# Three-branch gated token mixing, then a top-two routed expert FFN

A Trainium2 kernel in raw Bass, and a series of changes to it. Each change is traced through the code, then its result is given.

The sync queue streams 56 weight pairs. The scalar engine makes the high part of each pair and GpSimd the low part (`w_hi_ready`, `w_lo_ready`), and the tensor engine multiplies them in stages `PB` to `PW` into PSUM banks that the scalar and vector engines evacuate. Sums over the 1024 features in the mixing part go through matmuls with `ones`, counted by `stat`. The vector engine then builds the routing table `tab`, and GpSimd scatters the normalised tokens into `hs` by `pos`. A loop of `pairs` trips runs two 64-row items per trip through one expert each: load into `xg`, transpose, up, activation, down, store to `ys`. At the end GpSimd gathers two rows of `ys` per token, and semaphores order every step between queues.

## The inputs

The reference program's inputs, by name, type and shape:

~~~text
x: float32 [1, 512, 1024]
norm_mix: float32 [1, 1024]
w_in: float32 [1, 1024, 10240]
conv_a: float32 [1, 3, 1024]
w_a_out: float32 [1, 1024, 1024]
conv_b: float32 [1, 31, 1024]
ln_b_g: float32 [1, 1024]
ln_b_b: float32 [1, 1024]
w_b_out: float32 [1, 1024, 1024]
ln_c_g: float32 [1, 1024]
ln_c_b: float32 [1, 1024]
w_s: float32 [1, 8, 128, 128]
b_s: float32 [1, 8, 128]
w_c_out: float32 [1, 1024, 1024]
w_o: float32 [1, 1024, 1024]
norm_ffn: float32 [1, 1024]
w_group: float32 [1, 1024, 4]
b_group: float32 [1, 4]
w_router: float32 [1, 1024, 32]
b_router: float32 [1, 32]
w1: float32 [1, 32, 1024, 512]
w3: float32 [1, 32, 1024, 512]
w2: float32 [1, 32, 512, 1024]
norm_final: float32 [1024]
~~~

## The kernel

This version passes the check below. Parts that the changes do not touch are left out, as marked.

~~~python
from contextlib import ExitStack
import concourse.bass as bass
from concourse import mybir
F32 = mybir.dt.float32
F32R = mybir.dt.float32r
I32 = mybir.dt.int32
U32 = mybir.dt.uint32
ALU = mybir.AluOpType
ACT = mybir.ActivationFunctionType
AX = mybir.AxisListType
P = 128
D = 1024
T = 512
K = D // P
TT = T // P
TAPS_A, TAPS_B = 3, 31
PAD_A, PAD_B = TAPS_A // 2, TAPS_B // 2
G, EPG = 4, 8
E = G * EPG
FF = 512
SLOTS = 64
ITEMS = 2 * T // SLOTS + E
PAIRS_MIN = T // SLOTS
ITEMS_HS = ITEMS + 2
FILL_ROWS = P
FILLS = ITEMS_HS * SLOTS // FILL_ROWS
RMS_EPS, LN_EPS = 1e-6, 1e-5
BIG = 1e30
CREDIT = 2
PB, PC, PA1, PA2, PGA, PGC, PGB, PW, PEND = 0, 8, 16, 24, 28, 36, 44, 52, 56
C_ID, C_ONE, C_UP, C_THR, C_I32, C_I48, C_EVEN = 0, 128, 256, 384, 392, 424, 472
C_N = 496
V_CB, V_CA, V_GM, V_BG, V_BB, V_CG, V_CBI = 0, 31, 34, 35, 36, 37, 38
V_N = 39
def build(nc, xT, x, stream, params, wsT, bs, wr, rbias, gffn, gfin, w13, w2, consts, lower, out):
    with ExitStack() as ctx:
        def sem(name):
            return ctx.enter_context(nc.semaphore(name))
        KB = 1024
        base = (nc.sbuf_base + 63) // 64 * 64
        def at(name, shape, dt, offset):
            return nc.alloc_sbuf_tensor_at(name, shape, dt, offset=base + offset)
# ... lines 43 to 98 left out
        RT = R1 + 26 * KB + 256
# ... lines 100 to 102 left out
        def small_tile(name, shape, dt=F32):
            n = 4
            for s in shape[1:]:
                n *= s
            t = at(name, shape, dt, o[0])
            o[0] += (n + 31) // 32 * 32
            assert o[0] <= R2
            return t
# ... lines 111 to 123 left out
        def late_tile(name, shape, dt=F32):
            n = 4
            for s in shape[1:]:
                n *= s
            t = at(name, shape, dt, o2[0])
            o2[0] += (n + 31) // 32 * 32
            assert o2[0] <= R5 + 16 * KB
            return t
# ... lines 132 to 143 left out
        T_END, T_N, T_EXP = 0, E, E + 2
# ... lines 145 to 154 left out
        hs = nc.dram_tensor("hs", [ITEMS_HS * SLOTS, D], F32, kind="Internal").ap()
        ys = nc.dram_tensor("ys", [ITEMS_HS * SLOTS, D], F32, kind="Internal").ap()
        def bank(name, shape):
            return ctx.enter_context(nc.psum_tensor(name, shape, F32))
        mm = [[bank(f"mm{s}{j}", [P, T]) for j in range(2)] for s in range(2)]
        st = [bank(f"st{s}", [P, T]) for s in range(2)]
        tr = [bank(f"tr{s}", [P, TT, P]) for s in range(2)]
        px = [tr[s][:, :, :].rearrange("p a b -> p (a b)") for s in range(2)]
        names = """cst_ld par_ld x_ld tok_ld ws_ld g_ld fin_ld fill_done xsq_ready xsq_sum eps_set stat rms_root h_step
            h_ready h_hi_ready h_lo_ready w_hi_ready w_lo_ready mm_done b_free c_free a1_free a2_free ga_free gc_free
            gb_free w_free sig_ready ca_ready tap zb_conv vsum_done zsum_done v_centred v_sq v_sq_added
            z_centred z_sq z_sq_added v_root z_root v_step v_ready vt_ps vt_ready sp_ps sp_free sp_step zc_ready zc_hi_ready
            zc_lo_ready za_step za_ready za_hi_ready za_lo_ready z_root_inv zs_step zs_norm z_inv eup_ready fs_inv edge_set all_stored zs_sig zb_ready zb_hi_ready
            zb_lo_ready m_step m_ready m_hi_ready m_lo_ready o_copied o_tr x1_ready
            ss_ready rs_root rs_ready h2_ready h2_ps h2T_ready lg_ps r_step r_exp r_expd hot_ready cum_ps tab_ready
            pos_ready scattered x_done x_copied m13_done esig_ready eact_ready ea_ps ea_copied y_ps y_copied
            gathered fs_ready fs_root fs_step fin_ready out_done zero_set""".split()
        S = {n: sem(n) for n in names}
        raw_ld = [sem(f"raw_ld{s}") for s in range(2)]
# ... lines 174 to 180 left out
        def ot(m):
            return [sig[0], sig[1], tmp[0], tmp[1]][m % 4]
# ... lines 183 to 214 left out
        def _(pe):
            def tile(acc, s, j, hi, lo):
                for k in range(K):
                    nc.tensor.matmul(acc[:, :], w_hi[s][:, j, k, :], hi[:, k, :], start=(k == 0), stop=False)
                    nc.tensor.matmul(acc[:, :], w_hi[s][:, j, k, :], lo[:, k, :], start=False, stop=False)
                    last = nc.tensor.matmul(acc[:, :], w_lo[s][:, j, k, :], hi[:, k, :], start=False, stop=(k == K - 1))
                last.then_inc(S["mm_done"], 1)
            def pair(p, s, q, free, first, second, ready=None):
                pe.wait_ge(S["w_hi_ready"], p + 1)
                pe.wait_ge(S["w_lo_ready"], p + 1)
                pe.wait_ge(free, q + 1)
                tile(mm[s][0], s, 0, *first)
                if ready is not None:
                    pe.wait_ge(ready, K)
                tile(mm[s][1], s, 1, *second)
            def stage(base_pair, q0, pairs, free, first, second, ready=None):
                with pe.Fori(q0 // 2, (q0 + pairs) // 2) as i:
                    for s in range(2):
                        pair(2 * i + (base_pair + s), s, 2 * i + s, free, first, second, ready)
            h = (h_hi, h_lo)
            pe.wait_ge(S["cst_ld"], 16)
            pe.wait_ge(S["xsq_sum"], 3)
            nc.tensor.matmul(st[1][:, :], ones, xsq[:, 0, :], start=True, stop=True).then_inc(S["stat"], 1)
            pe.wait_ge(S["h_lo_ready"], K)
            pe.wait_ge(S["h_hi_ready"], K)
            pe.sem_inc(S["b_free"], CREDIT)
            stage(PB, 0, 8, S["b_free"], h, h)
            pe.wait_ge(S["b_free"], 8 + CREDIT)
            pe.sem_inc(S["c_free"], CREDIT)
            stage(PC, 0, 8, S["c_free"], h, h)
            pe.wait_ge(S["c_free"], 8 + CREDIT)
            pe.sem_inc(S["a1_free"], CREDIT)
            stage(PA1, 0, 8, S["a1_free"], h, h)
            pe.wait_ge(S["vsum_done"], K + 1)
            nc.tensor.matmul(st[0][:, :], ones, v_sum[:, :], start=True, stop=True).then_inc(S["stat"], 1)
            pe.wait_ge(S["a1_free"], 8 + CREDIT)
            pe.sem_inc(S["a2_free"], CREDIT)
            stage(PA2, 0, 4, S["a2_free"], h, h)
            pe.wait_ge(S["v_sq_added"], K - 1)
            nc.tensor.matmul(st[1][:, :], ones, sqv_sum[:, :], start=True, stop=True).then_inc(S["stat"], 1)
            pe.wait_ge(S["v_centred"], K)
            pe.wait_ge(S["zsum_done"], K + 1)
            nc.tensor.matmul(st[0][:, :], ones, z_sum[:, :], start=True, stop=True).then_inc(S["stat"], 1)
            pe.wait_ge(S["a2_free"], 4 + CREDIT)
            pe.sem_inc(S["ga_free"], CREDIT)
            stage(PGA, 0, 4, S["ga_free"], h, (za_hi, za_lo), S["za_lo_ready"])
            for m in range(K):
                pe.wait_ge(S["v_ready"], m + 1)
# ... lines 263 to 278 left out
            pe.wait_ge(S["v_root"], 1)
            nc.tensor.matmul(st[1][:, :], ones, sqz_sum[:, :], start=True, stop=True).then_inc(S["stat"], 1)
            pe.wait_ge(S["ga_free"], 8 + CREDIT)
            pe.sem_inc(S["gc_free"], CREDIT)
# ... lines 283 to 288 left out
            def out_transposes(m):
                pe.wait_ge(S["o_copied"], m + 1)
                if m >= 2:
                    pe.wait_ge(S["x1_ready"], m - 1)
                for n in range(TT):
                    last = nc.tensor.transpose(tr[m % 2][:, n, :], ot(m)[:, n * P:(n + 1) * P], ident)
                last.then_inc(S["o_tr"], 1)
# ... lines 296 to 325 left out
                nc.tensor.matmul(st[1][:, t * E:(t + 1) * E], upper, both[:, t, :], start=(t == 0), stop=True)
            for t in range(TT):
                last = nc.tensor.matmul(st[1][:, TT * E:(TT + 1) * E], ones, both[:, t, :],
                                        start=(t == 0), stop=(t == TT - 1))
            last.then_inc(S["cum_ps"], 1)
            pe.wait_ge(S["tab_ready"], 1)
            pairs = pe.value_load(tab[0:1, T_N:T_N + 1], min_val=PAIRS_MIN, max_val=ITEMS // 2)
            pe.sem_inc(S["m13_done"], 1)
            pe.sem_inc(S["y_ps"], 1)
            def rows_T(s):
                for k in range(K):
                    last = nc.tensor.transpose(px[s][:, k * SLOTS:(k + 1) * SLOTS], xg[s][:, k * P:(k + 1) * P],
                                               ident[0:SLOTS, 0:SLOTS])
                last.then_inc(S["x_done"], 1)
            def up(s, w):
                for k in range(K):
                    for j in range(2):
                        last = nc.tensor.matmul(mm[s][0][j * SLOTS:(j + 1) * SLOTS, :], xgT[s][:, k, :],
                                                ew13[w][:, k, j, :], start=(k == 0), stop=(k == K - 1))
                last.then_inc(S["m13_done"], 1)
            def down(s, w):
                for c in range(FF // P):
                    for j in range(2):
                        last = nc.tensor.matmul(mm[s][1][j * SLOTS:(j + 1) * SLOTS, :],
                                                eactT[s][:, c % 2, (c // 2) * SLOTS:(c // 2 + 1) * SLOTS],
                                                ew2[w][:, c, j * FF:(j + 1) * FF],
                                                start=(c == 0), stop=(c == FF // P - 1))
                last.then_inc(S["y_ps"], 1)
            pe.wait_ge(xg_ld[0], 16)
            rows_T(0)
            with pe.Fori(0, pairs) as i:
                for s in range(2):
                    n = 2 * i + s
                    e = pe.value_load(tab[0:1, ds(n + T_EXP, 1)], min_val=0, max_val=E - 1)
                    turn = pe.snap(e // 2 * 16 + 16)
                    odd = pe.snap(e % 2)
                    pe.wait_ge(xg_ld[1 - s], i * 16 + (16 if s == 0 else 32))
                    pe.wait_ge(S["x_copied"], n + 1)
                    with pe.If(odd == 0):
                        pe.wait_ge(w13_ld[0], turn)
                        up(s, 0)
                    with pe.Else():
                        pe.wait_ge(w13_ld[1], turn)
                        up(s, 1)
                    rows_T(1 - s)
                    pe.wait_ge(S["eact_ready"], n + 1)
                    for c in range(2):
                        last = nc.tensor.transpose(st[s][:, c * P:(c + 1) * P], eact[s][:, c * P:(c + 1) * P], ident)
                    last.then_inc(S["ea_ps"], 1)
                    pe.wait_ge(S["ea_copied"], n + 1)
                    with pe.If(odd == 0):
                        pe.wait_ge(w2_ld[0], turn)
                        down(s, 0)
                    with pe.Else():
                        pe.wait_ge(w2_ld[1], turn)
                        down(s, 1)
        @block.scalar
        def _(act):
            A = nc.scalar.activation
            def split(p, s, turn, done=None):
                if done is not None:
                    act.wait_ge(S["mm_done"], done)
                act.wait_ge(raw_ld[s], 16 * turn)
                A(w_hi[s][:, :, :, :], w_raw[s][:, :, :, :], ACT.Copy).then_inc(S["w_hi_ready"], 1)
            act.wait_ge(S["x_ld"], 16)
            for half in range(2):
# ... lines 392 to 395 left out
            act.wait_ge(S["eps_set"], 2)
            A(tmp[0][:, :], st[1][:, :], ACT.Sqrt, scale=1.0 / D, bias=eps_rms).then_inc(S["rms_root"], 1)
            for k in range(K):
                act.wait_ge(S["h_ready"], k + 1)
                A(h_hi[:, k, :], xt[:, k, :], ACT.Copy).then_inc(S["h_hi_ready"], 1)
            with act.Fori(0, 4) as i:
                for s in range(2):
# ... lines 403 to 432 left out
            act.wait_ge(S["stat"], 3)
            A(v_rstd, st[1][:, :], ACT.Sqrt, scale=1.0 / D, bias=eps_ln).then_inc(S["v_root"], 1)
            for m in range(K):
                act.wait_ge(S["z_centred"], m + 1)
                if m >= 3:
                    act.wait_ge(S["z_sq_added"], m - 2)
                A((sqz[m % 2] if m else sqz_sum)[:, :], zb[:, m, :], ACT.Square).then_inc(S["z_sq"], 1)
            def gate(p, s):
                act.wait_ge(S["mm_done"], 2 * p + 1)
                A(sig[s][:, :], mm[s][0][:, :], ACT.Sigmoid).then_inc(S["sig_ready"], 1)
            with act.Fori(0, 2) as i:
                for s in range(2):
# ... lines 445 to 447 left out
            for m in range(K):
                act.wait_ge(S["vt_ps"], m + 1)
                A(v[:, m, :], px[m % 2], ACT.Copy).then_inc(S["vt_ready"], 1)
            for m in range(K):
                act.wait_ge(S["zc_ready"], m + 1)
                A(zc_hi[:, m, :], u[:, m, :], ACT.Copy).then_inc(S["zc_hi_ready"], 1)
            with act.Fori(2, 4) as i:
                for s in range(2):
                    p = 2 * i + (PGA + s)
                    gate(p, s)
                    split(p, s, i + (PGA // 2 + 2), 2 * p + 2)
            act.wait_ge(S["stat"], 5)
            act.wait_ge(S["stat"], 4)
            A(z_rstd, st[1][:, :], ACT.Sqrt, scale=1.0 / D, bias=eps_ln).then_inc(S["z_root"], 1)
            with act.Fori(0, 4) as i:
                for s in range(2):
                    p, q = 2 * i + (PGC + s), 2 * i + s
                    act.wait_ge(S["zs_norm"], q + 1)
                    A(tmp[s][:, :], zb[:, ds(q, 1), :], ACT.Sigmoid,
                      scale=par[:, ds(q, 1), V_BG:V_BG + 1], bias=par[:, ds(q, 1), V_BB:V_BB + 1]).then_inc(S["zs_sig"], 1)
                    gate(p, s)
                    act.wait_ge(S["zb_ready"], q + 1)
                    A(zb_hi[:, ds(q, 1), :], zb[:, ds(q, 1), :], ACT.Copy).then_inc(S["zb_hi_ready"], 1)
                    split(p, s, i + (PGC // 2 + 2), 2 * p + 2)
            with act.Fori(0, 4) as i:
                for s in range(2):
                    p, q = 2 * i + (PGB + s), 2 * i + s
                    gate(p, s)
                    act.wait_ge(S["gb_free"], q + 1 + CREDIT)
                    A(m_hi[:, ds(q, 1), :], merged[:, ds(q, 1), :], ACT.Copy).then_inc(S["m_hi_ready"], 1)
                    split(p, s, i + (PGB // 2 + 2), 2 * p + 2)
            for q in range(4):
# ... lines 480 to 494 left out
            act.wait_ge(S["ss_ready"], TT)
            A(rstd, sum_sq, ACT.Sqrt, scale=1.0 / D, bias=eps_rms).then_inc(S["rs_root"], 1)
            for t in range(TT):
                for half in range(2):
                    act.wait_ge(S["h2_ps"], 2 * t + half + 1)
                    A(h2T[:, t, 4 * half:4 * half + 4, :].rearrange("p a b -> p (a b)"), mm[t % 2][half][:, :],
                      ACT.Copy).then_inc(S["h2T_ready"], 1)
            act.wait_ge(S["r_exp"], 1)
            A(gexp[:, :, :], gexp[:, :, :], ACT.Exp).then_inc(S["r_expd"], 1)
            act.wait_ge(S["r_exp"], 2)
            A(wgt[1][:, :], wgt[1][:, :], ACT.Exp).then_inc(S["r_expd"], 1)
            act.wait_ge(S["tab_ready"], 1)
            act.wait_ge(S["scattered"], 16 * 2 * TT)
            pairs = act.value_load(tab[0:1, T_N:T_N + 1], min_val=PAIRS_MIN, max_val=ITEMS // 2)
            def rows(s, n):
                act.wait_ge(S["x_done"], n + 1)
                A(xgT[s][:, :, :].rearrange("p a b -> p (a b)"), px[s], ACT.Copy).then_inc(S["x_copied"], 1)
            rows(0, 0)
            def item(s, n, stored):
                act.wait_ge(S["m13_done"], n + 2)
                A(esig[s][:, :], mm[s][0][:, 0:FF // 2], ACT.Sigmoid).then_inc(S["esig_ready"], 1)
                rows(1 - s, n + 1)
                act.wait_ge(S["ea_ps"], n + 1)
                A(eactT[s][:, :, :].rearrange("p a b -> p (a b)"), st[s][:, 0:2 * P], ACT.Copy).then_inc(S["ea_copied"], 1)
                if stored is not None:
                    act.wait_ge(y_st[s], stored)
                act.wait_ge(S["y_ps"], n + 2)
                A(ey[s][:, :], mm[s][1][:, :], ACT.Copy).then_inc(S["y_copied"], 1)
            for s in range(2):
                item(s, s, None)
            with act.Fori(1, pairs) as i:
                for s in range(2):
                    item(s, 2 * i + s, 32 * i)
            for t in range(TT):
                act.wait_ge(S["fs_ready"], t + 1)
                A(junk[:, :], x_tok[:, t, :], ACT.Square, accum_out=sum_sq[:, t:t + 1]).then_inc(S["ss_ready"], 1)
                act.wait_ge(S["ss_ready"], TT + t + 1)
                A(rstd[:, t:t + 1], sum_sq[:, t:t + 1], ACT.Sqrt, scale=1.0 / D, bias=eps_rms).then_inc(S["fs_root"], 1)
        @block.gpsimd
        def _(pool):
            TTo = nc.gpsimd.tensor_tensor
            nc.gpsimd.memset(zeros[:, :], 0.0).then_inc(S["zero_set"], 1)
            def split(p, s):
                pool.wait_ge(S["w_hi_ready"], p + 1)
                TTo(w_lo[s][:, :, :, :], w_raw[s][:, :, :, :], w_hi[s][:, :, :, :].bitcast(F32),
                    ALU.subtract).then_inc(S["w_lo_ready"], 1)
            for s in range(2):
                split(s, s)
            pool.wait_ge(S["zero_set"], 1)
            with pool.Fori(0, FILLS) as f:
                for slots in (hs, ys):
                    pool.dma_start(slots[ds(f * FILL_ROWS, FILL_ROWS), :], zeros[:, :]).then_inc(S["fill_done"], 16)
            def add(acc, x_ap, done, first):
                if first:
                    nc.gpsimd.tensor_copy(acc, x_ap).then_inc(done, 1)
                else:
                    TTo(acc, acc, x_ap, ALU.add).then_inc(done, 1)
            with pool.Fori(0, 4) as i:
                for s in range(2):
                    split(2 * i + (PB + 2 + s), s)
            nc.gpsimd.memset(v_sum[:, :], 0.0).then_inc(S["vsum_done"], 1)
            nc.gpsimd.memset(z_sum[:, :], 0.0).then_inc(S["zsum_done"], 1)
            with pool.Fori(0, 4) as i:
                for s in range(2):
                    q = 2 * i + s
                    pool.wait_ge(S["c_free"], q + 1 + CREDIT)
                    pool.wait_ge(S["vsum_done"], q + 1)
                    TTo(v_sum[:, :], v_sum[:, :], v[:, q, :], ALU.add).then_inc(S["vsum_done"], 1)
                    split(2 * i + (PC + 2 + s), s)
                pool.wait_ge(S["zb_conv"], i + 1)
                pool.wait_ge(S["zsum_done"], i + 1)
                TTo(z_sum[:, :], z_sum[:, :], zb[:, ds(i, 1), :], ALU.add).then_inc(S["zsum_done"], 1)
            with pool.Fori(0, 4) as i:
                for s in range(2):
                    split(2 * i + (PA1 + 2 + s), s)
                pool.wait_ge(S["zb_conv"], i + 5)
                pool.wait_ge(S["zsum_done"], i + 5)
                TTo(z_sum[:, :], z_sum[:, :], zb[:, ds(i + 4, 1), :], ALU.add).then_inc(S["zsum_done"], 1)
            pool.wait_ge(S["zsum_done"], K + 1)
            def squares(acc, ring, ready, added):
                for m in range(1, K):
                    pool.wait_ge(ready, m + 1)
                    if m >= 2:
                        pool.wait_ge(added, m - 1)
                    TTo(acc[:, :], acc[:, :], ring[m % 2][:, :], ALU.add).then_inc(added, 1)
            squares(sqv_sum, sqv, S["v_sq"], S["v_sq_added"])
            with pool.Fori(0, 2) as i:
                for s in range(2):
                    split(2 * i + (PA2 + 2 + s), s)
            pool.wait_ge(S["za_lo_ready"], K)
            pool.dma_start(ws_sb[:, :, :], wsT).then_inc(S["ws_ld"], 16)
            pool.dma_start(bs_sb[:, :, :].rearrange("p a b -> p (a b)"), bs.partition_broadcast(P)).then_inc(S["ws_ld"], 16)
            squares(sqz_sum, sqz, S["z_sq"], S["z_sq_added"])
            with pool.Fori(0, 4) as i:
                for s in range(2):
                    split(2 * i + (PGA + 2 + s), s)
            pool.wait_ge(S["sp_free"], K)
            pool.wait_ge(S["z_root"], 1)
            pool.dma_start(x_tok[:, :, :], x.rearrange("(t p) d -> p t d", p=P)).then_inc(S["tok_ld"], 16)
            with pool.Fori(0, (PEND - PGC) // 2 - 1) as i:
                for s in range(2):
                    split(2 * i + (PGC + 2 + s), s)
            pool.wait_ge(S["mm_done"], 2 * PW)
            pool.dma_start(gffn_sb[:, :], gffn.partition_broadcast(P)).then_inc(S["g_ld"], 16)
            pool.dma_start(lower_sb[:, :, :].rearrange("p a b -> p (a b)"), lower.partition_broadcast(P)).then_inc(S["g_ld"], 16)
            pool.dma_start(wr_sb[:, :, :], wr).then_inc(S["g_ld"], 16)
            pool.dma_start(rb_sb[:, :], rbias.partition_broadcast(P)).then_inc(S["g_ld"], 16)
            pool.wait_ge(S["fill_done"], 16 * 2 * FILLS)
            pool.wait_ge(S["pos_ready"], 1)
            pool.wait_ge(S["h2_ready"], TT)
            for k in range(2):
                for t in range(TT):
                    nc.gpsimd.indirect_dma_start(
                        hs[:, :], bass.IndirectOffsetOnAxis(ap=pos[:, k, t:t + 1], axis=0), h2[:, t, :], None,
                        bounds_check=ITEMS_HS * SLOTS - 1).then_inc(S["scattered"], 16)
            pool.wait_ge(S["scattered"], 16 * 2 * TT)
            pool.wait_ge(S["h2T_ready"], 2 * TT)
            pool.wait_ge(S["lg_ps"], 1)
            pool.dma_start(gfin_sb[:, :], gfin.partition_broadcast(P)).then_inc(S["fin_ld"], 16)
            pool.wait_ge(S["tab_ready"], 1)
            pairs = pool.value_load(tab[0:1, T_N:T_N + 1], min_val=PAIRS_MIN, max_val=ITEMS // 2)
            for s in range(2):
                pool.dma_start(xg[s][:, :], hs[s * SLOTS:(s + 1) * SLOTS, :]).then_inc(xg_ld[s], 16)
            with pool.Fori(0, pairs) as i:
                for s in range(2):
                    n = 2 * i + s
                    pool.wait_ge(S["x_done"], n + 1)
                    pool.dma_start(xg[s][:, :], hs[ds((n + 2) * SLOTS, SLOTS), :]).then_inc(xg_ld[s], 16)
                    pool.wait_ge(S["y_copied"], n + 1)
                    for j in range(2):
                        pool.dma_start(ys[ds(n * SLOTS, SLOTS), j * FF:(j + 1) * FF],
                                       ey[s][j * SLOTS:(j + 1) * SLOTS, :]).then_inc(y_st[s], 16)
            stored = pool.snap(pairs * 32)
            loaded = pool.snap(pairs * 16 + 16)
            for s in range(2):
                pool.wait_ge(y_st[s], stored)
                pool.wait_ge(xg_ld[s], loaded)
            pool.sem_inc(S["all_stored"], 1)
            pool.wait_ge(S["all_stored"], 1)
            for t in range(TT):
                for k in range(2):
                    nc.gpsimd.indirect_dma_start(
                        got[k][t][:, :], None, ys[:, :], bass.IndirectOffsetOnAxis(ap=pos[:, k, t:t + 1], axis=0),
                        bounds_check=ITEMS_HS * SLOTS - 1).then_inc(gathered[t], 16)
        @block.vector
        def _(dve):
            V = nc.vector
            STT, TTo, TS = V.scalar_tensor_tensor, V.tensor_tensor, V.tensor_scalar
            for edge in (zb_pad[:, :, 0:PAD_B], zb_pad[:, :, PAD_B + T:]):
                V.memset(edge, 0.0).then_inc(S["edge_set"], 1)
            V.memset(eps_rms, RMS_EPS).then_inc(S["eps_set"], 1)
            V.memset(eps_ln, LN_EPS).then_inc(S["eps_set"], 1)
            dve.wait_ge(S["xsq_ready"], 2)
            for step, n in enumerate((4, 2, 1)):
                TTo(xsq[:, 0:n, :], xsq[:, 0:n, :], xsq[:, n:2 * n, :], ALU.add).then_inc(S["xsq_sum"], 1)
                dve.wait_ge(S["xsq_sum"], step + 1)
            dve.wait_ge(S["rms_root"], 1)
            V.reciprocal(tmp[0][:, :], tmp[0][:, :]).then_inc(S["h_step"], 1)
            dve.wait_ge(S["h_step"], 1)
            dve.wait_ge(S["par_ld"], 16)
# ... lines 655 to 671 left out
            def taps_b(m, j0, j1):
                for j in range(j0, j1):
# ... lines 674 to 676 left out
                    if j < 2:
                        TS(acc, z, w, None, ALU.mult).then_inc(S["tap"], 1)
                    else:
                        dve.wait_ge(S["tap"], m * (TAPS_B + 1) + (j - 1))
                        STT(acc, z, w, acc, ALU.mult, ALU.add).then_inc(S["tap"], 1)
                if j1 == TAPS_B:
                    dve.wait_ge(S["tap"], m * (TAPS_B + 1) + TAPS_B)
                    TTo(zb[:, ds(m, 1), :], zb[:, ds(m, 1), :], tmp[0][:, :], ALU.add).then_inc(S["zb_conv"], 1)
                    dve.wait_ge(S["zb_conv"], m + 1)
                    dve.sem_inc(S["tap"], 1)
            HALF = (TAPS_B + 1) // 2
# ... lines 688 to 696 left out
                        .then_inc(S["a1_free"], 1)
                    taps_b(i + 4, *((0, HALF) if s == 0 else (HALF, TAPS_B)))
            dve.wait_ge(S["stat"], 2)
            for m in range(K):
                STT(v[:, m, :], st[0][:, :], -1.0 / D, v[:, m, :], ALU.mult, ALU.add).then_inc(S["v_centred"], 1)
            dve.wait_ge(S["a1_free"], 8 + CREDIT)
            dve.wait_ge(S["fill_done"], 16 * 2 * FILLS)
            with dve.Fori(0, 2) as i:
                for s in range(2):
                    p, q = 2 * i + (PA2 + s), 2 * i + s
                    for j in range(2):
                        m = 2 * q + j
                        for tap in range(TAPS_A):
                            c = ca_pad[:, ds(m, 1), tap:tap + T]
                            w = par[:, ds(m, 1), V_CA + tap:V_CA + tap + 1]
                            if tap == 0:
                                TS(sig[j][:, :], c, w, None, ALU.mult).then_inc(S["za_step"], 1)
                            else:
                                STT(sig[j][:, :], c, w, sig[j][:, :], ALU.mult, ALU.add).then_inc(S["za_step"], 1)
                            dve.wait_ge(S["za_step"], m * TAPS_A + (tap + 1))
                        dve.wait_ge(S["mm_done"], 2 * p + j + 1)
                        TTo(tmp[j][:, :], mm[s][j][:, :], sig[j][:, :], ALU.mult).then_inc(S["za_ready"], 1)
                    dve.wait_ge(S["za_ready"], 2 * q + 2)
                    dve.sem_inc(S["a2_free"], 1)
                    for j in range(2):
                        m = 2 * q + j
                        dve.wait_ge(S["za_hi_ready"], m + 1)
                        TTo(za_lo[:, ds(m, 1), :], tmp[j][:, :], za_hi[:, ds(m, 1), :].bitcast(F32), ALU.subtract)\
                            .then_inc(S["za_lo_ready"], 1)
            dve.wait_ge(S["v_root"], 1)
            V.reciprocal(v_rstd, v_rstd).then_inc(S["v_step"], 1)
            dve.wait_ge(S["v_step"], 1)
            for m in range(K):
                TTo(v[:, m, :], v[:, m, :], v_rstd, ALU.mult).then_inc(S["v_step"], 1)
            for m in range(K):
                dve.wait_ge(S["v_step"], m + 2)
                TS(v[:, m, :], v[:, m, :], par[:, m, V_CG:V_CG + 1], par[:, m, V_CBI:V_CBI + 1], ALU.mult, ALU.add)\
                    .then_inc(S["v_ready"], 1)
            dve.wait_ge(S["stat"], 4)
            for m in range(K):
                STT(zb[:, m, :], st[0][:, :], -1.0 / D, zb[:, m, :], ALU.mult, ALU.add).then_inc(S["z_centred"], 1)
            def first_gated(i0, i1):
                with dve.Fori(i0, i1) as i:
                    for s in range(2):
                        p, q = 2 * i + (PGA + s), 2 * i + s
                        dve.wait_ge(S["sig_ready"], q + 9)
                        dve.wait_ge(S["mm_done"], 2 * p + 2)
                        TTo(merged[:, ds(q, 1), :], mm[s][1][:, :], sig[s][:, :], ALU.mult).then_inc(S["ga_free"], 1)
            first_gated(0, 2)
            dve.wait_ge(S["ws_ld"], 32)
# ... lines 747 to 753 left out
            for m in range(K):
                dve.wait_ge(S["zc_hi_ready"], m + 1)
                TTo(zc_lo[:, m, :], u[:, m, :], zc_hi[:, m, :].bitcast(F32), ALU.subtract).then_inc(S["zc_lo_ready"], 1)
            first_gated(2, 4)
            dve.wait_ge(S["ga_free"], 8 + CREDIT)
            dve.wait_ge(S["z_root"], 1)
            V.reciprocal(z_rstd, z_rstd).then_inc(S["z_inv"], 1)
            dve.wait_ge(S["z_inv"], 1)
            def add_gated(p, q, s, first_sig, step, free):
                dve.wait_ge(S["sig_ready"], q + first_sig)
                dve.wait_ge(S["mm_done"], 2 * p + 2)
                TTo(sig[s][:, :], mm[s][1][:, :], sig[s][:, :], ALU.mult).then_inc(S["m_step"], 1)
                dve.wait_ge(S["m_step"], q + step)
                TTo(merged[:, ds(q, 1), :], merged[:, ds(q, 1), :], sig[s][:, :], ALU.add).then_inc(free, 1)
            with dve.Fori(0, 4) as i:
                for s in range(2):
                    p, q = 2 * i + (PGC + s), 2 * i + s
                    z = zb[:, ds(q, 1), :]
                    TTo(z, z, z_rstd, ALU.mult).then_inc(S["zs_norm"], 1)
                    dve.wait_ge(S["zs_sig"], q + 1)
                    TS(z, z, par[:, ds(q, 1), V_BG:V_BG + 1], par[:, ds(q, 1), V_BB:V_BB + 1], ALU.mult, ALU.add)\
                        .then_inc(S["zs_step"], 1)
                    dve.wait_ge(S["zs_step"], q + 1)
                    TTo(z, z, tmp[s][:, :], ALU.mult).then_inc(S["zb_ready"], 1)
                    add_gated(p, q, s, 17, 1, S["gc_free"])
                    dve.wait_ge(S["zb_hi_ready"], q + 1)
                    TTo(zb_lo[:, ds(q, 1), :], z, zb_hi[:, ds(q, 1), :].bitcast(F32), ALU.subtract)\
                        .then_inc(S["zb_lo_ready"], 1)
# ... lines 782 to 794 left out
            dve.wait_ge(S["rs_root"], 1)
            V.reciprocal(rstd, rstd).then_inc(S["rs_ready"], 1)
            dve.wait_ge(S["rs_ready"], 1)
            dve.wait_ge(S["g_ld"], 64)
# ... lines 799 to 802 left out
            def step(ins):
                steps[0] += 1
                ins.then_inc(S["r_step"], 1)
                dve.wait_ge(S["r_step"], steps[0])
            def over(ap, shape, axis):
                return ap.unsqueeze(axis).to_broadcast(shape)
            def first_max(values, top, hot, where, width):
                shape = [P, TT, width]
                index = over(cst[:, C_I32:C_I32 + width], shape, 1)
                step(V.tensor_reduce(top[:, :], values, AX.X, ALU.max))
                step(TTo(hot[:, :, :], values, over(top[:, :], shape, 2), ALU.is_equal))
                step(STT(hot[:, :, :], hot[:, :, :], -100.0, index, ALU.mult, ALU.add))
                step(V.tensor_reduce(where[:, :], hot[:, :, :], AX.X, ALU.min))
                step(STT(hot[:, :, :], index, -100.0, over(where[:, :], shape, 2), ALU.add, ALU.is_equal))
# ... lines 817 to 858 left out
            step(TTo(evens, iend[:, E - 1:E].to_broadcast([P, 24]), cst[:, C_EVEN:C_EVEN + 24], ALU.is_gt))
            step(V.tensor_reduce(tabf[:, 0:1], evens, AX.X, ALU.add))
            step(V.tensor_copy(tab[:, T_END:T_END + E], iend[:, :]))
            step(V.tensor_copy(tab[:, T_N:T_N + 1], tabf[:, 0:1]))
            step(V.tensor_copy(tab[:, T_EXP:T_EXP + 48], itemf[:, :]))
            dve.sem_inc(S["tab_ready"], 1)
            pairs = dve.value_load(tab[0:1, T_N:T_N + 1], min_val=PAIRS_MIN, max_val=ITEMS // 2)
            with dve.Fori(0, pairs) as i:
                for s in range(2):
                    n = 2 * i + s
                    dve.wait_ge(S["esig_ready"], n + 1)
                    TTo(eup[s][:, :], mm[s][0][:, 0:FF // 2], esig[s][:, :], ALU.mult).then_inc(S["eup_ready"], 1)
                    dve.wait_ge(S["eup_ready"], n + 1)
                    TTo(eact[s][:, :], mm[s][0][:, FF // 2:], eup[s][:, :], ALU.mult).then_inc(S["eact_ready"], 1)
            for t in range(TT):
                dve.wait_ge(gathered[t], 32)
                for k in range(2):
                    STT(x_tok[:, t, :], got[k][t][:, :], wgt[k][:, t:t + 1], x_tok[:, t, :], ALU.mult, ALU.add)\
                        .then_inc(S["fs_ready"] if k else S["fs_step"], 1)
                    if k == 0:
                        dve.wait_ge(S["fs_step"], t + 1)
            dve.wait_ge(S["fin_ld"], 16)
            for t in range(TT):
                dve.wait_ge(S["fs_root"], t + 1)
                V.reciprocal(rstd[:, t:t + 1], rstd[:, t:t + 1]).then_inc(S["fs_inv"], 1)
                dve.wait_ge(S["fs_inv"], t + 1)
                STT(x_tok[:, t, :], x_tok[:, t, :], rstd[:, t:t + 1], gfin_sb[:, :], ALU.mult, ALU.mult)\
                    .then_inc(S["fin_ready"], 1)
def kernel(x, norm_mix, w_in, conv_a, w_a_out, conv_b, ln_b_g, ln_b_b, w_b_out, ln_c_g, ln_c_b, w_s, b_s,
# ... lines 888 to 891 left out
    def tiles(w):
        return w.reshape(K, P, -1, P).transpose(2, 1, 0, 3)
    def features(a):
        return a.reshape(-1, K, P).transpose(2, 1, 0)
# ... lines 896 to 899 left out
    def two(a, b):
        return np.stack([a, b], axis=2)
    def own(a):
        return two(a[0::2], a[1::2])
# ... lines 904 to 937 left out
    for name, a in arrays.items():
        a = np.ascontiguousarray(a, np.float32)
        feed[f"in_{name}"] = a
        args.append(nc.dram_tensor(f"in_{name}", a.shape, F32, kind="ExternalInput").ap())
    args.append(nc.dram_tensor("out_dram", (T, D), F32, kind="ExternalOutput").ap())
# ... lines 943 to 946 left out
~~~

## The check

Each version is built for the chip and then run in the instruction-level simulator with its race detector on. The run must end, and the outputs must be finite and agree with the reference within bounds. A version can fail by a data race (a PSUM bank conflict among them), a semaphore race, a deadlock, NaN or inf, wrong values, a read of memory that it has not written, or a refusal by the build. The simulator fills memory that was never written with NaN and refuses most reads of bytes that still belong to an earlier tile.

## Change 1, to the kernel above

~~~diff
--- before.py
+++ after.py
@@ -164,7 +164,7 @@
             h_ready h_hi_ready h_lo_ready w_hi_ready w_lo_ready mm_done b_free c_free a1_free a2_free ga_free gc_free
             gb_free w_free sig_ready ca_ready tap zb_conv vsum_done zsum_done v_centred v_sq v_sq_added
             z_centred z_sq z_sq_added v_root z_root v_step v_ready vt_ps vt_ready sp_ps sp_free sp_step zc_ready zc_hi_ready
-            zc_lo_ready za_step za_ready za_hi_ready za_lo_ready z_root_inv zs_step zs_norm z_inv eup_ready fs_inv edge_set all_stored zs_sig zb_ready zb_hi_ready
+            zc_lo_ready za_step za_ready za_hi_ready za_lo_ready z_root_inv zs_step zs_norm z_inv eup_ready fs_inv edge_set zs_sig zb_ready zb_hi_ready
             zb_lo_ready m_step m_ready m_hi_ready m_lo_ready o_copied o_tr x1_ready
             ss_ready rs_root rs_ready h2_ready h2_ps h2T_ready lg_ps r_step r_exp r_expd hot_ready cum_ps tab_ready
             pos_ready scattered x_done x_copied m13_done esig_ready eact_ready ea_ps ea_copied y_ps y_copied
@@ -629,8 +629,7 @@
             for s in range(2):
                 pool.wait_ge(y_st[s], stored)
                 pool.wait_ge(xg_ld[s], loaded)
-            pool.sem_inc(S["all_stored"], 1)
-            pool.wait_ge(S["all_stored"], 1)
+            pool.drain()
             for t in range(TT):
                 for k in range(2):
                     nc.gpsimd.indirect_dma_start(
~~~

The change deletes the semaphore `all_stored` and puts `pool.drain()` where the GpSimd queue incremented it and waited on it, just before the gathers from `ys`. Two things are to be checked: whether every store into `ys` has landed before the first gather is issued, and whether the loads counted by `xg_ld` have finished writing `xg` before the gathers write `got`.

Each GpSimd trip issues two stores per `s`, one per `j`, each with `.then_inc(y_st[s], 16)`. Over `pairs` trips that is 32 × `pairs`, which is all of `stored = pool.snap(pairs * 32)`. The Trainium skill's page "DMA: Bandwidth & Descriptors" states that the full count means that all data has landed, and that a wait is taken on the issuing sequencer before dispatch. The gathers stand behind `pool.wait_ge(y_st[s], stored)` on that queue, so every `ys` store has landed first. `all_stored` was raised and awaited by this one queue, so it carried no count from another engine.

`xg_ld[s]` gets 16 from the load before the loop and 16 per trip, which is `loaded = pool.snap(pairs * 16 + 16)`, also awaited in full. The last transposes of `xg` bring `x_done` to 2 × `pairs` + 1. The scalar engine waits for that in `rows(1 - s, n + 1)` before its last `y_copied`, which GpSimd awaits before the last stores. No load and no read of `xg` is outstanding when `got` is written.

Verdict: it passes the check.

Result: the version passed the check.

## Change 2, on top of change 1

~~~diff
--- before.py
+++ after.py
@@ -329,10 +329,11 @@
                                         start=(t == 0), stop=(t == TT - 1))
             last.then_inc(S["cum_ps"], 1)
             pe.wait_ge(S["tab_ready"], 1)
-            pairs = pe.value_load(tab[0:1, T_N:T_N + 1], min_val=PAIRS_MIN, max_val=ITEMS // 2)
+            pairs = pe.value_load(tab[0:1, T_N:T_N + 1], min_val=1, max_val=ITEMS // 2)
             pe.sem_inc(S["m13_done"], 1)
             pe.sem_inc(S["y_ps"], 1)
-            def rows_T(s):
+            def rows_T(n, s, turn):
+                pe.wait_ge(xg_ld[s], 16 * turn)
                 for k in range(K):
                     last = nc.tensor.transpose(px[s][:, k * SLOTS:(k + 1) * SLOTS], xg[s][:, k * P:(k + 1) * P],
                                                ident[0:SLOTS, 0:SLOTS])
@@ -351,15 +352,13 @@
                                                 ew2[w][:, c, j * FF:(j + 1) * FF],
                                                 start=(c == 0), stop=(c == FF // P - 1))
                 last.then_inc(S["y_ps"], 1)
-            pe.wait_ge(xg_ld[0], 16)
-            rows_T(0)
+            rows_T(0, 0, 1)
             with pe.Fori(0, pairs) as i:
                 for s in range(2):
                     n = 2 * i + s
                     e = pe.value_load(tab[0:1, ds(n + T_EXP, 1)], min_val=0, max_val=E - 1)
                     turn = pe.snap(e // 2 * 16 + 16)
                     odd = pe.snap(e % 2)
-                    pe.wait_ge(xg_ld[1 - s], i * 16 + (16 if s == 0 else 32))
                     pe.wait_ge(S["x_copied"], n + 1)
                     with pe.If(odd == 0):
                         pe.wait_ge(w13_ld[0], turn)
@@ -367,7 +366,7 @@
                     with pe.Else():
                         pe.wait_ge(w13_ld[1], turn)
                         up(s, 1)
-                    rows_T(1 - s)
+                    rows_T(n + 1, 1 - s, i + 1 if s == 0 else i + 2)
                     pe.wait_ge(S["eact_ready"], n + 1)
                     for c in range(2):
                         last = nc.tensor.transpose(st[s][:, c * P:(c + 1) * P], eact[s][:, c * P:(c + 1) * P], ident)
@@ -541,9 +540,8 @@
             for s in range(2):
                 split(s, s)
             pool.wait_ge(S["zero_set"], 1)
-            with pool.Fori(0, FILLS) as f:
-                for slots in (hs, ys):
-                    pool.dma_start(slots[ds(f * FILL_ROWS, FILL_ROWS), :], zeros[:, :]).then_inc(S["fill_done"], 16)
+            for f in range(FILLS):
+                pool.dma_start(hs[f * FILL_ROWS:(f + 1) * FILL_ROWS, :], zeros[:, :]).then_inc(S["fill_done"], 16)
             def add(acc, x_ap, done, first):
                 if first:
                     nc.gpsimd.tensor_copy(acc, x_ap).then_inc(done, 1)
@@ -599,7 +597,7 @@
             pool.dma_start(lower_sb[:, :, :].rearrange("p a b -> p (a b)"), lower.partition_broadcast(P)).then_inc(S["g_ld"], 16)
             pool.dma_start(wr_sb[:, :, :], wr).then_inc(S["g_ld"], 16)
             pool.dma_start(rb_sb[:, :], rbias.partition_broadcast(P)).then_inc(S["g_ld"], 16)
-            pool.wait_ge(S["fill_done"], 16 * 2 * FILLS)
+            pool.wait_ge(S["fill_done"], 16 * FILLS)
             pool.wait_ge(S["pos_ready"], 1)
             pool.wait_ge(S["h2_ready"], TT)
             for k in range(2):
@@ -629,7 +627,6 @@
             for s in range(2):
                 pool.wait_ge(y_st[s], stored)
                 pool.wait_ge(xg_ld[s], loaded)
-            pool.drain()
             for t in range(TT):
                 for k in range(2):
                     nc.gpsimd.indirect_dma_start(
@@ -699,7 +696,7 @@
             for m in range(K):
                 STT(v[:, m, :], st[0][:, :], -1.0 / D, v[:, m, :], ALU.mult, ALU.add).then_inc(S["v_centred"], 1)
             dve.wait_ge(S["a1_free"], 8 + CREDIT)
-            dve.wait_ge(S["fill_done"], 16 * 2 * FILLS)
+            dve.wait_ge(S["fill_done"], 16 * FILLS)
             with dve.Fori(0, 2) as i:
                 for s in range(2):
                     p, q = 2 * i + (PA2 + s), 2 * i + s
~~~

The change stops zero-filling `ys`, unrolls the `hs` fill, drops `pool.drain()` before the gathers, moves the `xg_ld` wait into `rows_T`, and lowers one `min_val`. Two things are to be checked: whether every `ys` row that `pos` selects is stored before the gathers read it, and whether the `turn` passed to `rows_T` covers the load of `xg[s]` being transposed.

The scatter into `hs` and the gather from `ys` use the same `pos[:, k, t:t + 1]`. Item n loads the 64 rows of `hs` at n × 64 and stores both halves of the same 64 rows of `ys`. A selected row that no item stored would have given `STT` a zero in place of an expert's output, so the fill of `ys` never supplied a needed value. The stores total 32 × `pairs` per `y_st[s]`, and `pool.wait_ge(y_st[s], stored)` still stands before the gathers without the drain. `FILLS` is 50 × 64 / 128 = 25, so the `hs` fill covers all 3200 rows and raises `fill_done` to 400, the new `16 * FILLS`.

`xg[s]` gets load one before the loop and one more per trip. At `s == 0` the tensor engine transposes item 2i + 1, load i + 1 of `xg[1]`. At `s == 1` it transposes item 2i + 2, load i + 2 of `xg[0]`. Those are the turns passed, and the first call passes 1. The next load into a buffer waits for `x_done`, so each wait covers exactly the rows being transposed.

Verdict: it passes the check.

Result: the version passed the check.

## Change 3, on top of change 2

~~~diff
--- before.py
+++ after.py
@@ -20,7 +20,6 @@
 FF = 512
 SLOTS = 64
 ITEMS = 2 * T // SLOTS + E
-PAIRS_MIN = T // SLOTS
 ITEMS_HS = ITEMS + 2
 FILL_ROWS = P
 FILLS = ITEMS_HS * SLOTS // FILL_ROWS
@@ -504,26 +503,22 @@
             A(wgt[1][:, :], wgt[1][:, :], ACT.Exp).then_inc(S["r_expd"], 1)
             act.wait_ge(S["tab_ready"], 1)
             act.wait_ge(S["scattered"], 16 * 2 * TT)
-            pairs = act.value_load(tab[0:1, T_N:T_N + 1], min_val=PAIRS_MIN, max_val=ITEMS // 2)
+            pairs = act.value_load(tab[0:1, T_N:T_N + 1], min_val=1, max_val=ITEMS // 2)
             def rows(s, n):
                 act.wait_ge(S["x_done"], n + 1)
                 A(xgT[s][:, :, :].rearrange("p a b -> p (a b)"), px[s], ACT.Copy).then_inc(S["x_copied"], 1)
             rows(0, 0)
-            def item(s, n, stored):
-                act.wait_ge(S["m13_done"], n + 2)
-                A(esig[s][:, :], mm[s][0][:, 0:FF // 2], ACT.Sigmoid).then_inc(S["esig_ready"], 1)
-                rows(1 - s, n + 1)
-                act.wait_ge(S["ea_ps"], n + 1)
-                A(eactT[s][:, :, :].rearrange("p a b -> p (a b)"), st[s][:, 0:2 * P], ACT.Copy).then_inc(S["ea_copied"], 1)
-                if stored is not None:
-                    act.wait_ge(y_st[s], stored)
-                act.wait_ge(S["y_ps"], n + 2)
-                A(ey[s][:, :], mm[s][1][:, :], ACT.Copy).then_inc(S["y_copied"], 1)
-            for s in range(2):
-                item(s, s, None)
-            with act.Fori(1, pairs) as i:
-                for s in range(2):
-                    item(s, 2 * i + s, 32 * i)
+            with act.Fori(0, pairs) as i:
+                for s in range(2):
+                    n = 2 * i + s
+                    act.wait_ge(S["m13_done"], n + 2)
+                    A(esig[s][:, :], mm[s][0][:, 0:FF // 2], ACT.Sigmoid).then_inc(S["esig_ready"], 1)
+                    rows(1 - s, n + 1)
+                    act.wait_ge(S["ea_ps"], n + 1)
+                    A(eactT[s][:, :, :].rearrange("p a b -> p (a b)"), st[s][:, 0:2 * P], ACT.Copy).then_inc(S["ea_copied"], 1)
+                    act.wait_ge(S["y_ps"], n + 2)
+                    act.wait_ge(y_st[s], 32 * i + 32)
+                    A(ey[s][:, :], mm[s][1][:, :], ACT.Copy).then_inc(S["y_copied"], 1)
             for t in range(TT):
                 act.wait_ge(S["fs_ready"], t + 1)
                 A(junk[:, :], x_tok[:, t, :], ACT.Square, accum_out=sum_sq[:, t:t + 1]).then_inc(S["ss_ready"], 1)
@@ -589,7 +584,7 @@
             pool.wait_ge(S["sp_free"], K)
             pool.wait_ge(S["z_root"], 1)
             pool.dma_start(x_tok[:, :, :], x.rearrange("(t p) d -> p t d", p=P)).then_inc(S["tok_ld"], 16)
-            with pool.Fori(0, (PEND - PGC) // 2 - 1) as i:
+            with pool.Fori(0, 10) as i:
                 for s in range(2):
                     split(2 * i + (PGC + 2 + s), s)
             pool.wait_ge(S["mm_done"], 2 * PW)
@@ -609,9 +604,9 @@
             pool.wait_ge(S["h2T_ready"], 2 * TT)
             pool.wait_ge(S["lg_ps"], 1)
             pool.dma_start(gfin_sb[:, :], gfin.partition_broadcast(P)).then_inc(S["fin_ld"], 16)
-            pool.wait_ge(S["tab_ready"], 1)
-            pairs = pool.value_load(tab[0:1, T_N:T_N + 1], min_val=PAIRS_MIN, max_val=ITEMS // 2)
+            pairs = pool.value_load(tab[0:1, T_N:T_N + 1], min_val=1, max_val=ITEMS // 2)
             for s in range(2):
+                pool.sem_inc(y_st[s], 32)
                 pool.dma_start(xg[s][:, :], hs[s * SLOTS:(s + 1) * SLOTS, :]).then_inc(xg_ld[s], 16)
             with pool.Fori(0, pairs) as i:
                 for s in range(2):
@@ -622,11 +617,9 @@
                     for j in range(2):
                         pool.dma_start(ys[ds(n * SLOTS, SLOTS), j * FF:(j + 1) * FF],
                                        ey[s][j * SLOTS:(j + 1) * SLOTS, :]).then_inc(y_st[s], 16)
-            stored = pool.snap(pairs * 32)
-            loaded = pool.snap(pairs * 16 + 16)
             for s in range(2):
-                pool.wait_ge(y_st[s], stored)
-                pool.wait_ge(xg_ld[s], loaded)
+                pool.wait_ge(y_st[s], pairs * 32 + 32)
+                pool.wait_ge(xg_ld[s], pairs * 16 + 16)
             for t in range(TT):
                 for k in range(2):
                     nc.gpsimd.indirect_dma_start(
@@ -858,7 +851,7 @@
             step(V.tensor_copy(tab[:, T_N:T_N + 1], tabf[:, 0:1]))
             step(V.tensor_copy(tab[:, T_EXP:T_EXP + 48], itemf[:, :]))
             dve.sem_inc(S["tab_ready"], 1)
-            pairs = dve.value_load(tab[0:1, T_N:T_N + 1], min_val=PAIRS_MIN, max_val=ITEMS // 2)
+            pairs = dve.value_load(tab[0:1, T_N:T_N + 1], min_val=1, max_val=ITEMS // 2)
             with dve.Fori(0, pairs) as i:
                 for s in range(2):
                     n = 2 * i + s
~~~

The change removes `PAIRS_MIN`, merges the scalar item loop using a `y_st` credit, gives one GpSimd `split` loop the literal count 10, and drops GpSimd's `tab_ready` wait. Two things are to be checked: whether every `split` in that loop has a matching `w_hi_ready` increment, and whether `tab` is written before GpSimd loads `pairs` from it.

`(PEND - PGC) // 2 - 1` is (56 - 36) // 2 - 1 = 9, and nine trips of `split(2 * i + (PGC + 2 + s), s)` cover pairs 38 to 55. The literal 10 adds i = 9, that is pairs 56 and 57. Split 56 waits for `w_hi_ready` at 57. The stage bases run from `PB` = 0 to `PEND` = 56, so the weight pairs are 0 to 55, and the scalar engine's `split` raises `w_hi_ready` once per pair. The count stops at 56 and GpSimd stays at that wait.

The four DMAs that raise `g_ld` to 64 stand behind the loop on the same queue. The vector engine stops at `dve.wait_ge(S["g_ld"], 64)`, before `dve.sem_inc(S["tab_ready"], 1)`. The scalar engine has finished its splits and stops no later than `act.wait_ge(S["tab_ready"], 1)`. No queue can raise `w_hi_ready` again, and the queues behind `g_ld` and `tab_ready` stop with GpSimd.

GpSimd's load of `pairs` loses the wait for the count raised after the copies into `tab`, a second fault. It stands behind the loop and is never reached.

Verdict: it deadlocks.

Result: the version deadlocked.

~~~text
DeadlockException: Deadlock detected!
simulate(): machine quiescent with 28 timeline(s) still parked — deadlock:
  core 0 I-1600: parked on SemWait { wait: SyncWait { sync_type: semaphore, id: 177, ant_name: Some("h2_ready"), wait_mode: sem_ge_imm, wait_value: Some(1), wait_reg: None }, receive_overhead_ns: 12 }
  core 0 I-197: parked on SemWait { wait: SyncWait { sync_type: semaphore, id: 186, ant_name: Some("tab_ready"), wait_mode: sem_ge_imm, wait_value: Some(1), wait_reg: None }, receive_overhead_ns: 0 }
  core 0 I-2555: parked on SemWait { wait: SyncWait { sync_type: semaphore, id: 178, ant_name: Some("h2_ps"), wait_mode: sem_ge_imm, wait_value: Some(1), wait_reg: None }, receive_overhead_ns: 8 }
[cut]
~~~

## Change 4, on top of change 2

~~~diff
--- before.py
+++ after.py
@@ -245,7 +245,7 @@
             pe.wait_ge(S["c_free"], 8 + CREDIT)
             pe.sem_inc(S["a1_free"], CREDIT)
             stage(PA1, 0, 8, S["a1_free"], h, h)
-            pe.wait_ge(S["vsum_done"], K + 1)
+            pe.wait_ge(S["vsum_done"], K)
             nc.tensor.matmul(st[0][:, :], ones, v_sum[:, :], start=True, stop=True).then_inc(S["stat"], 1)
             pe.wait_ge(S["a1_free"], 8 + CREDIT)
             pe.sem_inc(S["a2_free"], CREDIT)
@@ -253,7 +253,7 @@
             pe.wait_ge(S["v_sq_added"], K - 1)
             nc.tensor.matmul(st[1][:, :], ones, sqv_sum[:, :], start=True, stop=True).then_inc(S["stat"], 1)
             pe.wait_ge(S["v_centred"], K)
-            pe.wait_ge(S["zsum_done"], K + 1)
+            pe.wait_ge(S["zsum_done"], K)
             nc.tensor.matmul(st[0][:, :], ones, z_sum[:, :], start=True, stop=True).then_inc(S["stat"], 1)
             pe.wait_ge(S["a2_free"], 4 + CREDIT)
             pe.sem_inc(S["ga_free"], CREDIT)
~~~

The change lowers the tensor engine's waits on `vsum_done` and `zsum_done` from `K + 1` to `K` before the matmuls that read `v_sum` and `z_sum`. Two things are to be checked: whether the last add into `v_sum` is ordered before the matmul that reads it, and whether the last add into `z_sum` is ordered before the matmul that reads it.

`vsum_done` is raised once by the memset and once by each of eight adds, nine in all, so a wait for `K` = 8 can pass with the add of q = 7 outstanding. That add stands just before `split(2 * i + (PC + 2 + s), s)` at i = 3, s = 1, which is pair 17. Before the `v_sum` matmul the tensor engine runs `stage(PA1, 0, 8, S["a1_free"], h, h)`, pairs 16 to 23, whose last wait on `w_lo_ready` asks for 24, the split of pair 23. The Trainium skill's "GPSIMD Engine Reference" states that a core starts an instruction only after its share of the one before, and that completion needs all eight cores. That later split's increment therefore follows the add.

`zsum_done` also ends at nine: the memset, four adds in the `PC` loop and four in the `PA1` loop. GpSimd itself then takes `pool.wait_ge(S["zsum_done"], K + 1)` and only afterwards runs the seven adds that raise `v_sq_added`. The tensor engine passes `pe.wait_ge(S["v_sq_added"], K - 1)` before the matmul on `z_sum`, so the ninth increment precedes that read.

Verdict: it passes the check.

Result: the version passed the check.
